# Modulated two-branch attention block followed by a product-key expert layer

A Trainium2 kernel in Tile, and a series of changes to it. Each change is traced through the code, then its result is given.

The kernel processes 512 tokens in four blocks of 128: it derives modulation vectors from `ccol`, runs four pairs of stick-breaking heads and four pairs of sliding-window heads, and projects the group-normalised result into a residual layer norm. Large fp32 products are formed from float32r `hi` and `lo` parts, three matmuls per chunk. The expert layer picks sixteen keys per head with `top16`; token block 0 then fetches its expert rows, one per token at a time, by indirect DMA into `gat` tiles. Blocks 1 to 3 go through dense weights staged in `w_d`, with a loop over 128 expert slots that accumulates into six PSUM banks while `stash` holds activated scores 32 slots ahead. All buffers are pool tiles, and Tile derives the waits and the slot reuse from which instructions read and write them.

## The inputs

The reference program's inputs, by name, type and shape:

~~~text
x: float32 [1, 512, 1024]
c: float32 [1, 1024]
w_ada: float32 [1, 1024, 6144]
b_ada: float32 [1, 6144]
w_in: float32 [1, 1024, 2304]
swa_sinks: float32 [1, 8]
group_norm_a: float32 [1, 512]
group_norm_b: float32 [1, 512]
w_out: float32 [1, 1024, 1024]
ln1_g: float32 [1, 1024]
ln1_b: float32 [1, 1024]
peer_w_q: float32 [1, 1024, 2048]
peer_sub_keys: float32 [1, 8, 2, 128, 128]
peer_u: float32 [1, 16384, 1024]
peer_v: float32 [1, 16384, 1024]
ln2_g: float32 [1, 1024]
ln2_b: float32 [1, 1024]
~~~

## The kernel

This version passes the check below.

~~~python
import math
from contextlib import ExitStack
import concourse.bass as bass
import concourse.tile as tile
from concourse import mybir
from concourse._compat import with_exitstack
F32 = mybir.dt.float32
F32R = mybir.dt.float32r
BF16 = mybir.dt.bfloat16
I32 = mybir.dt.int32
U32 = mybir.dt.uint32
AF = mybir.ActivationFunctionType
OP = mybir.AluOpType
AX = mybir.AxisListType
PSUM = bass.MemoryType.PSUM
DRAM = bass.MemoryType.DRAM
P = 128
D = 1024
DC = 8
S = 512
TB = 4
HD = 64
NH = 8
NK = 128
TOPK = 16
NHP = 16
EPS = 1e-5
ALPHA = 2.0 ** 0.25
NEG = -1e30
LOWEST = -3.0e38
ND = 384
TG = 32
NTG = ND // TG
LOOK = 32
WR = 4
RING = 6
UNITS_A = 216
EARLY = 2
LATE = 5
CW = 80
STAIR = [(0, 1, 16, 0), (1, 1, 8, 16), (2, 1, 5, 24), (3, 1, 4, 32),
         (4, 1, 3, 40), (5, 3, 2, 48), (8, 8, 1, 72)]
def _d(nc, name, ap, eng=None):
    pass
@with_exitstack
def tile_block(ctx, tc, xr, xT, ccol, wada, bcol, brow, wqk, wv, sinks, gncol, wout,
               ln1c, ln1r, wq, keys, u_rows, uT, v_rows, ln2r, out):
    nc = tc.nc
    V, A, G, T = nc.vector, nc.scalar, nc.gpsimd, nc.tensor
    const = ctx.enter_context(tc.tile_pool(name="const", bufs=1))
    keep = ctx.enter_context(tc.tile_pool(name="keep", bufs=1))
    dram = ctx.enter_context(tc.tile_pool(name="dram", bufs=1, space=DRAM))
    wsp = ctx.enter_context(tc.tile_pool(name="wsp", bufs=2))
    small = ctx.enter_context(tc.tile_pool(name="small", bufs=2))
    x1_d = dram.tile([S, D], F32, name="x1_d")
    w_d = dram.tile([NTG, P, NK * TG], F32, name="w_d")
    ones = const.tile([P, P], F32, name="ones")
    V.memset(ones, 1.0)
    ident = const.tile([P, P], F32, name="ident")
    G.affine_select(out=ident, in_=ones, pattern=[[1, P]], compare_op=OP.is_equal, fill=0.0,
                    base=0, channel_multiplier=-1)
    iota = const.tile([P, NK], F32, name="iota")
    G.iota(iota, pattern=[[1, NK]], base=0, channel_multiplier=0, allow_small_or_imprecise_dtypes=True)
    iota16 = const.tile([P, P, TOPK], BF16, name="iota16")
    G.iota(iota16, pattern=[[0, P], [1, TOPK]], base=0, channel_multiplier=0, allow_small_or_imprecise_dtypes=True)
    gate2 = keep.tile([P, D], F32, name="gate2")
    def split(src, hi, lo, eng=None):
        A.activation(hi, src, AF.Copy)
        (eng or V).tensor_tensor(lo, src, hi.bitcast(F32), op=OP.subtract)
    def load_split(src, shape, tag, pool, eng=None, rawtag=None, rawbufs=None):
        raw = pool.tile(shape, F32, name=f"{tag}raw", tag=rawtag or f"{tag}raw", bufs=rawbufs)
        nc.sync.dma_start(raw, src)
        hi = pool.tile(shape, F32R, name=f"{tag}hi", tag=f"{tag}hi")
        lo = pool.tile(shape, F32R, name=f"{tag}lo", tag=f"{tag}lo")
        split(raw, hi, lo, eng)
        return hi, lo
    def rsqrt(y, var, tmp):
        v, t = tmp
        V.tensor_scalar(v, var, EPS, None, op0=OP.add)
        A.activation(y, v, AF.Ln)
        A.activation(y, y, AF.Exp, scale=-0.5)
        V.tensor_tensor(t, y, y, op=OP.mult)
        V.tensor_tensor(t, t, v, op=OP.mult)
        V.tensor_scalar(t, t, -0.5, 1.5, op0=OP.mult, op1=OP.add)
        V.tensor_tensor(y, y, t, op=OP.mult)
    def layer_norm_core(r, xn, pool, nm, eng=None):
        st = pool.tile([P, 2, 6], F32, name=f"{nm}st")
        for i in range(2):
            V.bn_stats(out=st[:, i, :], in_=r[:, i * 512:(i + 1) * 512])
        mv = pool.tile([P, 2], F32, name=f"{nm}mv")
        V.bn_aggr(out=mv, in_=st)
        rs = pool.tile([P, 1], F32, name=f"{nm}rs")
        tm = pool.tile([P, 2], F32, name=f"{nm}tm")
        rsqrt(rs, mv[:, 1:2], [tm[:, 0:1], tm[:, 1:2]])
        if eng is None:
            V.tensor_scalar(xn, r, mv[:, 0:1], rs, op0=OP.subtract, op1=OP.mult)
        else:
            nb = pool.tile([P, 1], F32, name=f"{nm}nb")
            V.scalar_tensor_tensor(nb, mv[:, 0:1], -1.0, rs, op0=OP.mult, op1=OP.mult)
            A.activation(xn, r, AF.Identity, scale=rs, bias=nb)
    with ExitStack() as front:
        fc = front.enter_context(tc.tile_pool(name="fc", bufs=1, side="right", reuse_waits="tile"))
        fa_cm = tc.tile_pool(name="fa", bufs=2, side="right")
        fa = fa_cm.__enter__()
        fw_cm = tc.tile_pool(name="fw", bufs=2)
        fw = fw_cm.__enter__()
        ps_cm = tc.tile_pool(name="psf", bufs=2, space=PSUM)
        ps = ps_cm.__enter__()
        cc = fc.tile([P, DC], F32, name="cc")
        nc.sync.dma_start(cc, ccol)
        bc = fc.tile([P, 48], F32, name="bc")
        nc.sync.dma_start(bc, bcol)
        silu = fc.tile([P, DC], F32, name="silu")
        A.activation(silu, cc, AF.Exp, scale=-1.0)
        V.tensor_scalar(silu, silu, 1.0, None, op0=OP.add)
        V.reciprocal(silu, silu)
        V.tensor_tensor(silu, silu, cc, op=OP.mult)
        adac = fc.tile([P, 48], F32, name="adac")
        def ada_acc(g):
            acc = fa.tile([P, D], F32, name="acc", bufs=1)
            for q in range(4):
                w = fa.tile([P, 2, D], F32, name="wa", tag="big", bufs=4)
                nc.sync.dma_start(w, wada[g, :, q * 2 * D:(q + 1) * 2 * D].rearrange("p (c n) -> p c n", c=2))
                for i in range(2):
                    dc = q * 2 + i
                    if dc == 0:
                        V.tensor_scalar(acc, w[:, i], silu[:, 0:1], None, op0=OP.mult)
                    else:
                        V.scalar_tensor_tensor(acc, w[:, i], silu[:, dc:dc + 1], acc, op0=OP.mult, op1=OP.add)
            return acc
        def ada_cols(g):
            acc = ada_acc(g)
            p = ps.tile([P, 512], F32, name="adap", tag="m", bufs=1)
            for dc in range(DC):
                T.matmul(p[:, dc:dc + 1], acc[:, dc * P:(dc + 1) * P], ones[:, 0:1], start=True, stop=True,
                         skip_group_check=True)
            V.tensor_tensor(adac[:, g * 8:g * 8 + 8], p[:, :DC], bc[:, g * 8:g * 8 + 8], op=OP.add)
        def ada_rows(g, dst, i):
            acc = ada_acc(g)
            bb = fa.tile([P, D], F32, name="bb", bufs=1)
            nc.sync.dma_start(bb, brow[i:i + 1, :].to_broadcast([P, D]))
            for h in range(2):
                p = ps.tile([P, 512], F32, name="adap", tag="m", bufs=1)
                T.matmul(p, ones, acc[:, h * 512:(h + 1) * 512], start=True, stop=True)
                V.tensor_tensor(dst[:, h * 512:(h + 1) * 512], p, bb[:, h * 512:(h + 1) * 512], op=OP.add)
        hhi = fc.tile([P, DC, S], F32R, name="hhi")
        hlo = fc.tile([P, DC, S], F32R, name="hlo")
        ada_cols(0)
        ada_cols(1)
        oT = fw.tile([P, DC, S], F32, name="oT", bufs=1)
        xts = []
        for dc in range(DC):
            xt = oT[:, dc]
            nc.sync.dma_start(xt, xT[:, dc * S:(dc + 1) * S])
            xts.append(xt)
        sc1 = fc.tile([P, DC], F32, name="sc1")
        V.tensor_scalar(sc1, adac[:, 8:16], 1.0, None, op0=OP.add)
        for dc in range(DC):
            xt = xts[dc]
            if dc % 2:
                A.activation(xt, xt, AF.Identity, scale=sc1[:, dc:dc + 1], bias=adac[:, dc:dc + 1])
            else:
                V.tensor_scalar(xt, xt, sc1[:, dc:dc + 1], adac[:, dc:dc + 1], op0=OP.mult, op1=OP.add)
            split(xt, hhi[:, dc], hlo[:, dc])
        def proj_chunk(i, nm):
            hi, lo = load_split(wqk[i].rearrange("p (c n) -> p c n", c=DC), [P, DC, P], "u", wsp)
            p = ps.tile([P, S], F32, name="pj", tag="m", bufs=1)
            for dc in range(DC):
                for n, (a, b) in enumerate(((hi, hhi), (hi, hlo), (lo, hhi))):
                    T.matmul(p, a[:, dc], b[:, dc], start=(dc == 0 and n == 0), stop=(dc == DC - 1 and n == 2))
            o = fw.tile([P, S], F32, name=nm, tag=nm)
            A.activation(o, p, AF.Copy, scale=0.125 if nm[0] == "q" else 1.0)
            return o
        vr = fw.tile([P, TB, 640], F32, name="vr", bufs=1)
        def proj_v():
            for half in range(2):
                raw = fa.tile([P, DC, 320], F32, name="vwraw", tag="big", bufs=4)
                nc.sync.dma_start(raw, wv[:, half].rearrange("p (c n) -> p c n", c=DC))
                hi = fa.tile([P, DC, 320], F32R, name="vwhi", tag="big", bufs=4)
                lo = fa.tile([P, DC, 320], F32R, name="vwlo", tag="big", bufs=4)
                split(raw, hi, lo)
                for tb in range(TB):
                    p = ps.tile([P, S], F32, name="pj", tag="m", bufs=1)
                    t = slice(tb * P, (tb + 1) * P)
                    for dc in range(DC):
                        for n, (a, b) in enumerate(((hhi, hi), (hhi, lo), (hlo, hi))):
                            T.matmul(p[:, :320], a[:, dc, t], b[:, dc], start=(dc == 0 and n == 0),
                                     stop=(dc == DC - 1 and n == 2))
                    A.activation(vr[:, tb, half * 320:(half + 1) * 320], p[:, :320], AF.Copy)
        negtri = fw.tile([P, P], F32, name="negtri", bufs=1)
        negone = fw.tile([P, P], F32, name="negone", bufs=1)
        V.memset(negone, -1.0)
        G.affine_select(out=negtri, in_=negone, pattern=[[-1, P]], compare_op=OP.is_ge, fill=0.0,
                        base=0, channel_multiplier=1)
        ZO = {0: 0, 1: 512, 3: 896, 2: 1024}
        ZW = 1280
        def causal(t):
            v3 = t.rearrange("p (a b) -> p a b", b=512)[:, :, :P] if t.shape[1] % 512 == 0 else None
            assert v3 is not None
            G.affine_select(out=v3, in_=v3, pattern=[[0, 3], [1, P]], compare_op=OP.is_gt, fill=0.0,
                            base=0, channel_multiplier=-1)
            G.affine_select(out=t[:, 896:1024], in_=t[:, 896:1024], pattern=[[1, P]], compare_op=OP.is_gt, fill=0.0,
                            base=0, channel_multiplier=-1)
        def finish_o(o, c):
            A.activation(oT[:, c], o, AF.Copy)
            g = c // 4
            if c % 4 == 0:
                A.activation(sqa[:, g], o, AF.Square)
                return
            sq = fw.tile([P, S], F32, name="sq")
            A.activation(sq, o, AF.Square)
            G.tensor_tensor(sqa[:, g], sqa[:, g], sq, op=OP.add)
        sqa = fw.tile([P, 2, S], F32, name="sqa", bufs=1)
        def sb_pair(j, qt, kt):
            o = ps.tile([P, S], F32, name="oacc", tag="o")
            for r in range(2):
                rs = slice(r * HD, (r + 1) * HD)
                z = ps.tile([P, 1536], F32, name="z", tag="z", bufs=1)
                for kb in range(TB):
                    n = S - kb * P
                    T.matmul(z[:, ZO[kb]:ZO[kb] + n], kt[rs, kb * P:(kb + 1) * P], qt[rs, kb * P:],
                             start=(kb != 3), stop=False, skip_group_check=True)
                e = fw.tile([P, 1536], F32, name="e", bufs=3)
                A.activation(e[:, :ZW], z[:, :ZW], AF.Abs)
                A.activation(e[:, :ZW], e[:, :ZW], AF.Exp, scale=-1.0)
                A.activation(e[:, :ZW], e[:, :ZW], AF.Ln, bias=1.0)
                sp = e
                V.scalar_tensor_tensor(sp[:, :ZW], z[:, :ZW], 0.0, e[:, :ZW], op0=OP.max, op1=OP.add)
                causal(sp)
                for kb in range(TB):
                    n = S - kb * P
                    T.matmul(z[:, ZO[kb]:ZO[kb] + n], negtri, sp[:, ZO[kb]:ZO[kb] + n], start=False,
                             stop=(kb == 3), skip_group_check=True)
                    for k2 in range(kb + 1, TB):
                        n2 = S - k2 * P
                        T.matmul(z[:, ZO[kb] + n - n2:ZO[kb] + n], negone, sp[:, ZO[k2]:ZO[k2] + n2],
                                 start=False, stop=(k2 == 3), skip_group_check=True)
                a = e
                A.activation(a[:, :ZW], z[:, :ZW], AF.Exp)
                causal(a)
                h = 2 * j + r
                for kb in range(TB):
                    n = S - kb * P
                    T.matmul(o[rs, kb * P:], vr[:, kb, 128 + h * HD:128 + (h + 1) * HD], a[:, ZO[kb]:ZO[kb] + n],
                             start=(kb == 0), stop=(kb == 3), skip_group_check=True)
            finish_o(o, 4 + j)
        sink = fw.tile([P, NH], F32, name="sink", bufs=1)
        nc.sync.dma_start(sink, sinks.to_broadcast([P, NH]))
        dist = fw.tile([P, 2 * P], F32, name="dist", bufs=1)
        G.iota(dist, pattern=[[-1, 2 * P]], base=P, channel_multiplier=1, allow_small_or_imprecise_dtypes=True)
        def swa_pair(j, qt, kt):
            prs = fw.tile([P, TB, 2, 2 * P], F32, name="prs", bufs=1)
            nm = small.tile([P, TB, 2], F32, name="nm")
            den = small.tile([P, TB, 2], F32, name="den")
            bias = fw.tile([P, 2, 2 * P], F32, name="bias", bufs=1)
            for r in range(2):
                h = j + 4 * r
                V.tensor_scalar(bias[:, r], dist, -(2.0 ** (-(h + 1.0))), None, op0=OP.mult)
            for keep_op, base, cm, st in ((OP.is_ge, P, 1, -1), (OP.is_gt, 0, -1, 1)):
                G.affine_select(out=bias, in_=bias, pattern=[[0, 2], [st, 2 * P]], compare_op=keep_op, fill=NEG,
                                base=base, channel_multiplier=cm)
            for qh in range(2):
                for r in range(2):
                    h = j + 4 * r
                    rs = slice(r * HD, (r + 1) * HD)
                    z = ps.tile([P, 2, 2 * P], F32, name="zs", tag="s")
                    for q2 in range(2):
                        qb = 2 * qh + q2
                        k0 = P if qb == 0 else 0
                        T.matmul(z[:, q2, k0:], qt[rs, qb * P:(qb + 1) * P],
                                 kt[rs, (qb - 1) * P + k0:(qb + 1) * P], start=True, stop=True, skip_group_check=True)
                    for q2 in range(2):
                        qb = 2 * qh + q2
                        k0 = P if qb == 0 else 0
                        V.tensor_tensor_reduce(out=prs[:, qb, r, k0:], in0=z[:, q2, k0:], in1=bias[:, r, k0:],
                                               scale=1.0, scalar=sink[:, h:h + 1], op0=OP.add, op1=OP.max,
                                               accum_out=nm[:, qb, r:r + 1])
            V.tensor_scalar(nm, nm, -1.0, None, op0=OP.mult)
            es = small.tile([P, TB, 2], F32, name="es")
            for r in range(2):
                h = j + 4 * r
                V.tensor_scalar(es[:, :, r], nm[:, :, r], sink[:, h:h + 1], None, op0=OP.add)
            A.activation(es, es, AF.Exp)
            for qb in range(TB):
                k0 = P if qb == 0 else 0
                for r in range(2):
                    A.activation(prs[:, qb, r, k0:], prs[:, qb, r, k0:], AF.Exp, bias=nm[:, qb, r:r + 1],
                                 accum_out=den[:, qb, r:r + 1])
            V.tensor_tensor(den, den, es, op=OP.add)
            V.reciprocal(den, den)
            for qb in range(TB):
                k0 = P if qb == 0 else 0
                for r in range(2):
                    V.tensor_scalar(prs[:, qb, r, k0:], prs[:, qb, r, k0:], den[:, qb, r:r + 1], None, op0=OP.mult)
            o = ps.tile([P, S], F32, name="oacc", tag="o")
            for r in range(2):
                blocks = [(qb, kb) for qb in range(TB) for kb in ((qb - 1, qb) if qb else (qb,))]
                for n0 in (0, 4):
                    part = blocks[n0:n0 + 4]
                    w = len(part) * P
                    pt = ps.tile([P, 512], F32, name="pt", tag="s")
                    for n, (qb, kb) in enumerate(part):
                        c0 = P if kb == qb else 0
                        T.transpose(pt[:, n * P:(n + 1) * P], prs[:, qb, r, c0:c0 + P], ident)
                    pts = fw.tile([P, 512], F32, name="pts")
                    A.activation(pts[:, :w], pt[:, :w], AF.Copy)
                    for n, (qb, kb) in enumerate(part):
                        T.matmul(o[r * HD:(r + 1) * HD, qb * P:(qb + 1) * P], vr[:, kb, r * HD:(r + 1) * HD],
                                 pts[:, n * P:(n + 1) * P], start=(n == 0 and n0 == 0), stop=(n0 == 4 and n == 2),
                                 skip_group_check=True)
            finish_o(o, j)
        gate1 = fc.tile([P, D], F32, name="gate1")
        q0, k0 = proj_chunk(0, "q"), proj_chunk(1, "k")
        proj_v()
        ka, qa = proj_chunk(8, "ka"), proj_chunk(9, "qa")
        for j in range(4):
            sb_pair(j, q0, k0)
            if j < 3:
                q0, k0 = proj_chunk(2 * j + 2, "q"), proj_chunk(2 * j + 3, "k")
            swa_pair(j, qa, ka)
            if j < 3:
                qa = proj_chunk(10 + j, "qa")
            if j == 0:
                ada_rows(2, gate1, 0)
            elif j == 1:
                ada_cols(3)
            elif j == 2:
                ada_cols(4)
                ada_rows(5, gate2, 1)
        _d(nc, "adac", adac[:, 0:16])
        _d(nc, "gate1", gate1)
        _d(nc, "gate2", gate2)
        _d(nc, "vr", vr)
        _d(nc, "oT", oT)
        gn = fc.tile([P, DC], F32, name="gn")
        nc.sync.dma_start(gn, gncol)
        ohi, olo = hhi, hlo
        for g in (1, 0):
            p = ps.tile([P, S], F32, name="ssp", tag="m", bufs=1)
            T.matmul(p, ones, sqa[:, g], start=True, stop=True)
            ms = fw.tile([P, 3, S], F32, name="ms", tag="e", bufs=3)
            rst = fw.tile([P, 3, S], F32, name="rst", tag="e", bufs=3)
            A.activation(ms[:, 0], p, AF.Copy, scale=1.0 / 512)
            rsqrt(rst[:, 0], ms[:, 0], [ms[:, 1], ms[:, 2]])
            for c in range(4 * g, 4 * g + 4):
                V.scalar_tensor_tensor(oT[:, c], oT[:, c], gn[:, c:c + 1], rst[:, 0], op0=OP.mult, op1=OP.mult)
                split(oT[:, c], ohi[:, c], olo[:, c])
        ps_cm.__exit__(None, None, None)
        ps = front.enter_context(tc.tile_pool(name="psc", bufs=2, space=PSUM, reuse_waits="tile"))
        fw_cm.__exit__(None, None, None)
        fa_cm.__exit__(None, None, None)
        hk = ctx.enter_context(tc.tile_pool(name="hk", bufs=1, reuse_waits="tile"))
        fo = front.enter_context(tc.tile_pool(name="fo", bufs=1, side="right", reuse_waits="tile"))
        h2hi = hk.tile([P, DC, S], F32R, name="h2hi")
        h2lo = hk.tile([P, DC, S], F32R, name="h2lo")
        h2row = hk.tile([P, D], F32, name="h2row")
        wo = []
        for c in range(DC):
            raw = wsp.tile([P, D], F32, name="uraw", tag="uraw")
            nc.sync.dma_start(raw, wout[c])
            hi = fo.tile([P, D], F32R, name=f"wohi{c}")
            lo = fo.tile([P, D], F32R, name=f"wolo{c}")
            split(raw, hi, lo)
            wo.append((hi, lo))
        lng = fo.tile([P, D], F32, name="lng")
        nc.sync.dma_start(lng, ln1r[0:1, :].to_broadcast([P, D]))
        lnb = fo.tile([P, D], F32, name="lnb")
        nc.sync.dma_start(lnb, ln1r[1:2, :].to_broadcast([P, D]))
        l1c = fo.tile([P, 2 * DC], F32, name="l1c")
        nc.sync.dma_start(l1c, ln1c)
        sc2 = fo.tile([P, DC], F32, name="sc2")
        V.tensor_scalar(sc2, adac[:, 32:40], 1.0, None, op0=OP.add)
        ca = fo.tile([P, DC], F32, name="ca")
        cb = fo.tile([P, DC], F32, name="cb")
        V.tensor_tensor(ca, l1c[:, :DC], sc2, op=OP.mult)
        V.tensor_tensor(cb, l1c[:, DC:], sc2, op=OP.mult)
        V.tensor_tensor(cb, cb, adac[:, 24:32], op=OP.add)
        for tb in (1, 2, 3, 0):
            t = slice(tb * P, (tb + 1) * P)
            z = ps.tile([P, D], F32, name="zm")
            for n_c, c in enumerate((4, 5, 6, 7, 0, 1, 2, 3)):
                hi, lo = wo[c]
                for h in range(2):
                    d = slice(h * 512, (h + 1) * 512)
                    for n, (a, b) in enumerate(((ohi, hi), (ohi, lo), (olo, hi))):
                        T.matmul(z[:, d], a[:, c, t], b[:, d], start=(n_c == 0 and n == 0),
                                 stop=(n_c == DC - 1 and n == 2), skip_group_check=True)
            xrow = fo.tile([P, D], F32, name="xrow", bufs=2)
            nc.sync.dma_start(xrow, xr[t, :])
            r = fo.tile([P, D], F32, name="r", bufs=2)
            V.tensor_tensor(r, z[:, :D], gate1, op=OP.mult)
            V.scalar_tensor_tensor(r, xrow, ALPHA, r, op0=OP.mult, op1=OP.add)
            layer_norm_core(r, r, small, "l1")
            x1 = fo.tile([P, D], F32, name="x1")
            G.tensor_tensor(x1, r, lng, op=OP.mult)
            G.tensor_tensor(x1, x1, lnb, op=OP.add)
            nc.sync.dma_start(x1_d[t, :], x1)
            zt = ps.tile([P, D], F32, name="zt")
            h2 = fo.tile([P, DC, P], F32, name="h2")
            for c in range(DC):
                T.transpose(zt[:, c * P:(c + 1) * P], r[:, c * P:(c + 1) * P], ident)
            for c in range(DC):
                if c % 2:
                    A.activation(h2[:, c], zt[:, c * P:(c + 1) * P], AF.Identity, scale=ca[:, c:c + 1],
                                 bias=cb[:, c:c + 1])
                else:
                    V.tensor_scalar(h2[:, c], zt[:, c * P:(c + 1) * P], ca[:, c:c + 1], cb[:, c:c + 1],
                                    op0=OP.mult, op1=OP.add)
            split(h2, h2hi[:, :, t], h2lo[:, :, t])
            if tb == 0:
                zr = ps.tile([P, D], F32, name="zr", tag="zt")
                for c in range(DC):
                    T.transpose(zr[:, c * P:(c + 1) * P], h2[:, c], ident)
                A.activation(h2row, zr[:, :D], AF.Copy)
        _d(nc, "h2row", h2row)
        _d(nc, "h2hi", h2hi.bitcast(F32))
    mid = ctx.enter_context(tc.tile_pool(name="mid", bufs=1, reuse_waits="tile"))
    ring = ctx.enter_context(tc.tile_pool(name="ring", bufs=LOOK, reuse_waits="tile"))
    ps = ctx.enter_context(tc.tile_pool(name="psm", bufs=1, space=PSUM, reuse_waits="tile"))
    idx = mid.tile([P, P], I32, name="idx")
    hd = mid.tile([P, P], F32, name="hd")
    cf = mid.tile([P, P], F32, name="cf")
    g0k = mid.tile([P, P], F32, name="g0k")
    y0 = mid.tile([P, D], F32, name="y0")
    mw_cm = tc.tile_pool(name="mw", bufs=2, reuse_waits="tile")
    mw = mw_cm.__enter__()
    def bank(tag, nm, shape=(P, 512), bufs=None):
        return ps.tile(list(shape), F32, name=nm, tag=tag, bufs=bufs)
    kt = mw.tile([P, NHP, NK], F32, name="kt", tag="stage", bufs=2)
    nc.sync.dma_start(kt, keys.rearrange("p (a n) -> p a n", a=NHP))
    tsv = mw.tile([P, TB, NHP, TOPK], F32, name="tsv", bufs=1)
    tsi = mw.tile([P, TB, NHP, TOPK], U32, name="tsi", bufs=1)
    bsv = mw.tile([P, TB, NH, TOPK], F32, name="bsv", bufs=1)
    bsp = mw.tile([P, TB, NH, TOPK], U32, name="bsp", bufs=1)
    def top16(src, scratch, vals, idx):
        V.max(out=vals[:, 0:8], in_=src)
        V.max_index(out=idx[:, 0:8], in_max=vals[:, 0:8], in_values=src)
        V.match_replace(out=scratch, in_to_replace=vals[:, 0:8], in_values=src, imm_value=LOWEST)
        V.max(out=vals[:, 8:16], in_=scratch)
        V.max_index(out=idx[:, 8:16], in_max=vals[:, 8:16], in_values=scratch)
    stash = {}
    def u_slot(s):
        hi, lo = load_split(uT[s].rearrange("p (c n) -> p c n", c=DC), [P, DC, P], "u", wsp)
        p = bank("h", "ph", bufs=2)
        for dc in range(DC):
            for n, (a, b) in enumerate(((hi, h2hi), (hi, h2lo), (lo, h2hi))):
                T.matmul(p[:, :ND], a[:, dc], b[:, dc, P:], start=(dc == 0 and n == 0),
                         stop=(dc == DC - 1 and n == 2))
        st = ring.tile([P, ND], F32, name="stash")
        A.activation(st, p[:, :ND], AF.Gelu_apprx_tanh)
        stash[s] = st
    for s in range(EARLY):
        u_slot(s)
    for hp in range(NHP):
        hi, lo = load_split(wq[hp].rearrange("p (c n) -> p c n", c=DC), [P, DC, P], "u", wsp, G)
        p = bank("h", "pq", bufs=2)
        for dc in range(DC):
            for n, (a, b) in enumerate(((hi, h2hi), (hi, h2lo), (lo, h2hi))):
                T.matmul(p, a[:, dc], b[:, dc], start=(dc == 0 and n == 0), stop=(dc == DC - 1 and n == 2))
        qt = mw.tile([P, S], F32, name="qt")
        A.activation(qt, p, AF.Copy)
        p2 = bank(f"y{hp % 2}", "psc")
        for tb in range(TB):
            T.matmul(p2[:, tb * P:(tb + 1) * P], qt[:, tb * P:(tb + 1) * P], kt[:, hp], start=True, stop=True,
                     skip_group_check=True)
        sc = mw.tile([P, TB, NK], F32, name="sc")
        A.activation(sc, p2.rearrange("p (a n) -> p a n", a=TB), AF.Copy)
        for tb in range(TB):
            scr = mw.tile([P, NK], F32, name="scr")
            top16(sc[:, tb], scr, tsv[:, tb, hp], tsi[:, tb, hp])
        if hp % 2:
            h = hp // 2
            cand = mw.tile([P, TB, CW], F32, name="cand")
            G.memset(cand, LOWEST)
            for a, na, nb, o in STAIR:
                st = 8 if na == 3 else nb
                c = cand[:, :, o:o + na * st].rearrange("p t (a b) -> p t a b", b=st)[:, :, :, :nb]
                V.tensor_tensor(c, tsv[:, :, hp - 1, a:a + na, None].to_broadcast([P, TB, na, nb]),
                                tsv[:, :, hp, None, 0:nb].to_broadcast([P, TB, na, nb]), op=OP.add)
            for tb in range(TB):
                scr = mw.tile([P, CW], F32, name="scr2")
                top16(cand[:, tb], scr, bsv[:, tb, h], bsp[:, tb, h])
    def lookup(dst, sel, table):
        oh = mw.tile([P, P, TOPK], BF16, name="oh", bufs=1)
        V.tensor_tensor(oh, iota16, sel[:, :, None].to_broadcast([P, P, TOPK]), op=OP.is_equal)
        o4 = oh.rearrange("p (h k) a -> p h k a", h=NH)
        V.tensor_tensor(o4, o4, table[:, :, None, :].to_broadcast([P, NH, TOPK, TOPK]), op=OP.mult)
        w = TOPK // 2
        while w >= 1:
            o = oh[:, :, :w] if w > 1 else dst[:, :, None]
            V.tensor_tensor(o, oh[:, :, :w], oh[:, :, w:2 * w], op=OP.add)
            w //= 2
    def level2(tb):
        bs, pos = bsv[:, tb], bsp[:, tb].rearrange("p h k -> p (h k)")
        tmp = lambda nm, dt=F32: mw.tile([P, P], dt, name=nm, bufs=1)
        pf, m1, m2, mk, d = tmp("pf"), tmp("m1"), tmp("m2"), tmp("mk"), tmp("d")
        mi, bi = tmp("mi", U32), tmp("bi", U32)
        ab = mw.tile([P, 2, P], BF16, name="ab")
        V.tensor_copy(pf, pos)
        V.tensor_scalar(m1, pf, 16.0, None, op0=OP.is_ge)
        V.tensor_scalar(m2, pf, 72.0, None, op0=OP.is_ge)
        V.tensor_scalar(mk, m1, -8.0, 15.0, op0=OP.mult, op1=OP.add)
        V.scalar_tensor_tensor(mi, m2, -7.0, mk, op0=OP.mult, op1=OP.add)
        V.tensor_tensor(bi, pos, mi, op=OP.bitwise_and)
        V.tensor_copy(ab[:, 1], bi)
        V.tensor_tensor(d, pf, ab[:, 1], op=OP.subtract)
        V.tensor_scalar(mk, m2, 0.875, 0.125, op0=OP.mult, op1=OP.add)
        V.tensor_tensor(d, d, mk, op=OP.mult)
        V.tensor_tensor(d, d, m1, op=OP.subtract)
        V.scalar_tensor_tensor(ab[:, 0], m2, -63.0, d, op0=OP.mult, op1=OP.add)
        tib = mw.tile([P, NHP, TOPK], BF16, name="tib")
        V.tensor_copy(tib, tsi[:, tb])
        tb4 = tib.rearrange("p (h e) k -> p h e k", e=2)
        i1 = mw.tile([P, P], F32, name="i1")
        i2 = mw.tile([P, P], F32, name="i2")
        lookup(i1, ab[:, 0], tb4[:, :, 0])
        lookup(i2, ab[:, 1], tb4[:, :, 1])
        g = mw.tile([P, NH, TOPK], F32, name="g")
        V.tensor_tensor(g, bs, bs[:, :, 0:1].to_broadcast([P, NH, TOPK]), op=OP.subtract)
        A.activation(g, g, AF.Exp)
        gs = mw.tile([P, NH], F32, name="gs")
        V.tensor_reduce(gs, g, axis=AX.X, op=OP.add)
        V.reciprocal(gs, gs)
        V.tensor_tensor(g, g, gs[:, :, None].to_broadcast([P, NH, TOPK]), op=OP.mult)
        _d(nc, f"i1_{tb}", i1)
        _d(nc, f"i2_{tb}", i2)
        _d(nc, f"g_{tb}", g)
        return i1, i2, g.rearrange("p h k -> p (h k)")
    groups = ND // 4
    for tb in range(1, TB):
        i1, i2, g = level2(tb)
        p = bank(f"y{tb % 2}", "ptr")
        tr = mw.tile([P, 4, P], F32, name="tr")
        for n, t in enumerate((i1, i2, g)):
            T.transpose(p[:, n * P:(n + 1) * P], t, ident)
        A.activation(tr[:, 0:3], p[:, :384].rearrange("p (a n) -> p a n", a=3), AF.Copy)
        A.activation(tr[:, 3], p[:, P:2 * P], AF.Copy, scale=-1.0)
        for tq in range(4):
            tg = (tb - 1) * 4 + tq
            stage = mw.tile([P, NK, TG], F32, name="stage", tag="stage", bufs=2)
            for t4 in range(TG // 4):
                p = bank(f"y{2 + t4 % 4}", "pw")
                t = tq * TG + t4 * 4
                o1 = mw.tile([P, 4, NK], F32, name="o1", bufs=2)
                oa = mw.tile([P, 2, NK], F32, name="oa", bufs=2)
                op = mw.tile([P, 2, NK], F32, name="op", bufs=2)
                for k in range(4):
                    V.tensor_scalar(o1[:, k], iota, tr[:, 0, t + k:t + k + 1], tr[:, 2, t + k:t + k + 1],
                                    op0=OP.is_equal, op1=OP.mult)
                for k in range(2):
                    G.tensor_scalar(op[:, k], iota, tr[:, 1, t + k:t + k + 1], None, op0=OP.is_equal)
                    A.activation(oa[:, k], iota, AF.Abs, bias=tr[:, 3, t + 2 + k:t + 3 + k])
                A.activation(oa, oa, AF.Relu, scale=-1.0, bias=1.0)
                for k in range(4):
                    T.matmul(p[:, k * P:(k + 1) * P], op[:, k] if k < 2 else oa[:, k - 2], o1[:, k], start=True,
                             stop=True, skip_group_check=True)
                A.activation(stage[:, :, t4 * 4:t4 * 4 + 4], p.rearrange("p (k n) -> p n k", k=4), AF.Copy)
                n = (tg * TG) // 4 + t4 + 1
                while len(stash) < EARLY + n * (LOOK - EARLY - LATE) // groups:
                    u_slot(len(stash))
            nc.sync.dma_start(w_d[tg].rearrange("p (n t) -> p n t", t=TG), stage)
    i1, i2, g0 = level2(0)
    V.scalar_tensor_tensor(idx, i1, float(NK), i2, op0=OP.mult, op1=OP.add)
    V.tensor_copy(g0k, g0)
    mw_cm.__exit__(None, None, None)
    mw = ctx.enter_context(tc.tile_pool(name="mv", bufs=2, reuse_waits="tile"))
    def gather(rows, k):
        t = mw.tile([P, D], F32, name="gat", bufs=RING)
        G.indirect_dma_start(out=t, out_offset=None, in_=rows,
                             in_offset=bass.IndirectOffsetOnAxis(ap=idx[:, k:k + 1], axis=0))
        return t
    def unit(n):
        if n < P:
            t = gather(u_rows, n)
            scr = mw.tile([P, D], F32, name="gscr", bufs=1)
            V.tensor_tensor_reduce(out=scr, in0=t, in1=h2row, scale=1.0, scalar=0.0, op0=OP.mult, op1=OP.add,
                                   accum_out=hd[:, n:n + 1])
            return
        if n == P:
            A.activation(cf, hd, AF.Gelu_apprx_tanh)
            V.tensor_tensor(cf, cf, g0k, op=OP.mult)
        k = n - P
        t = gather(v_rows, k)
        if k == 0:
            V.tensor_scalar(y0, t, cf[:, 0:1], None, op0=OP.mult)
        else:
            V.scalar_tensor_tensor(y0, t, cf[:, k:k + 1], y0, op0=OP.mult, op1=OP.add)
    ybank = None
    wt = None
    gn_done = 0
    while len(stash) < LOOK:
        u_slot(len(stash))
    for s in range(LOOK, NK + LOOK):
        if s < NK:
            u_slot(s)
        i = s - LOOK
        if ybank is None:
            ybank = [[bank(f"y{2 * b + h}", f"yb{b}{h}") for h in range(2)] for b in range(3)]
        if i % WR == 0:
            wt = mw.tile([P, NTG, WR, TG], F32, name="wt")
            nc.sync.dma_start(wt.rearrange("p g r t -> p g (r t)"),
                              w_d[:, :, i * TG:(i + WR) * TG].rearrange("g p n -> p g n"))
        hi, lo = load_split(v_rows[i * P:(i + 1) * P, :], [P, D], "v", mw, None, "gat", RING)
        gt = mw.tile([P, NTG, TG], F32, name="gt")
        V.tensor_tensor(gt, stash.pop(i).rearrange("p (a t) -> p a t", t=TG), wt[:, :, i % WR, :], op=OP.mult)
        gt = gt.rearrange("p a t -> p (a t)")
        ghi = mw.tile([P, ND], F32R, name="ghi")
        glo = mw.tile([P, ND], F32R, name="glo")
        split(gt, ghi, glo)
        for b in range(3):
            t = slice(b * P, (b + 1) * P)
            for n, (x, y) in enumerate(((ghi, hi), (ghi, lo), (glo, hi))):
                for h in range(2):
                    T.matmul(ybank[b][h], x[:, t], y[:, h * 512:(h + 1) * 512], start=(i == 0 and n == 0),
                             stop=(i == NK - 1 and n == 2))
        want = UNITS_A * (i + 1) // (NK - LOOK) if i < NK - LOOK else UNITS_A + (256 - UNITS_A) * (i + 1 - NK + LOOK) // LOOK
        while gn_done < want:
            unit(gn_done)
            gn_done += 1
    lng = mw.tile([P, D], F32, name="lng2", bufs=1)
    nc.sync.dma_start(lng, ln2r[0:1, :].to_broadcast([P, D]))
    lnb = mw.tile([P, D], F32, name="lnb2", bufs=1)
    nc.sync.dma_start(lnb, ln2r[1:2, :].to_broadcast([P, D]))
    for tb in (0, 1, 2, 3):
        t = slice(tb * P, (tb + 1) * P)
        x1 = mw.tile([P, D], F32, name="x1b", tag="gat", bufs=RING)
        nc.sync.dma_start(x1, x1_d[t, :])
        r = mw.tile([P, D], F32, name="r2", tag="gat", bufs=RING)
        if tb == 0:
            V.tensor_tensor(r, y0, gate2, op=OP.mult)
        else:
            for h in range(2):
                d = slice(h * 512, (h + 1) * 512)
                V.tensor_tensor(r[:, d], ybank[tb - 1][h], gate2[:, d], op=OP.mult)
        V.scalar_tensor_tensor(r, x1, ALPHA, r, op0=OP.mult, op1=OP.add)
        layer_norm_core(r, r, small, "l2", A)
        e = V if tb == 3 else G
        e.tensor_tensor(r, r, lng, op=OP.mult)
        e.tensor_tensor(r, r, lnb, op=OP.add)
        nc.sync.dma_start(out[t, :], r)
def _layouts(i):
    import numpy as np
    f = {k: np.asarray(a) for k, a in i.items()}
    cc = np.ascontiguousarray
    def chunks(w):
        n = w.shape[1] // P
        return cc(w.reshape(DC, P, n, P).transpose(2, 1, 0, 3)).reshape(n, P, DC * P)
    w_in = f["w_in"][0]
    qa, ka, va = w_in[:, :512], w_in[:, 512:640], w_in[:, 640:768]
    qb, kb, vb = w_in[:, 768:1280], w_in[:, 1280:1792], w_in[:, 1792:2304]
    order = [h for j in range(4) for h in (j, j + 4)]
    cols = np.concatenate([np.arange(h * HD, (h + 1) * HD) for h in order])
    pieces = []
    for j in range(4):
        pieces += [qb[:, j * P:(j + 1) * P], kb[:, j * P:(j + 1) * P]]
    pieces += [ka, qa[:, cols]]
    wv = np.concatenate([va, vb], 1)
    rows = np.concatenate([cols, np.arange(512, 1024)])
    gn = np.concatenate([f["group_norm_a"][0], f["group_norm_b"][0]])[rows]
    x = f["x"][0]
    u = f["peer_u"][0]
    return [
        ("xr", x),
        ("xT", x.T.reshape(DC, P, S).transpose(1, 0, 2).reshape(P, DC * S)),
        ("ccol", f["c"][0].reshape(DC, P).T),
        ("wada", f["w_ada"][0].reshape(DC, P, 6, D).transpose(2, 1, 0, 3).reshape(6, P, DC * D)),
        ("bcol", f["b_ada"][0].reshape(48, P).T),
        ("brow", f["b_ada"][0].reshape(6, D)[[2, 5]]),
        ("wqk", chunks(np.concatenate(pieces, 1))),
        ("wv", wv.reshape(DC, P, 2, 320).transpose(1, 2, 0, 3).reshape(P, 2, DC * 320)),
        ("sinks", f["swa_sinks"].reshape(1, NH)),
        ("gncol", gn.reshape(DC, P).T),
        ("wout", f["w_out"][0][rows].reshape(DC, P, D)),
        ("ln1c", np.concatenate([f["ln1_g"].reshape(DC, P).T, f["ln1_b"].reshape(DC, P).T], 1)),
        ("ln1r", np.concatenate([f["ln1_g"], f["ln1_b"]], 0)),
        ("wq", chunks(f["peer_w_q"][0])),
        ("keys", f["peer_sub_keys"][0].reshape(NHP, NK, P).transpose(2, 0, 1).reshape(P, NHP * NK)),
        ("u_rows", u),
        ("uT", u.reshape(NK, P, DC, P).transpose(0, 3, 2, 1).reshape(NK, P, DC * P)),
        ("v_rows", f["peer_v"][0]),
        ("ln2r", np.concatenate([f["ln2_g"], f["ln2_b"]], 0)),
    ]
def kernel(**inputs):
    import numpy as _np
    import concourse.bacc as _bacc
    import concourse.tile as _tile
    from concourse import mybir as _mybir
    from concourse.bass_utils import run_bass_kernel_spmd as _run
    nc = _bacc.Bacc("TRN2", target_bir_lowering=False, num_devices=1)
    arrays, args = {}, []
    for name, a in _layouts(inputs):
        a = _np.ascontiguousarray(a)
        arrays[f"in_{name}_dram"] = a
        args.append(nc.dram_tensor(f"in_{name}_dram", a.shape, _mybir.dt.from_np(a.dtype), kind="ExternalInput").ap())
    out = nc.dram_tensor("out_0_dram", (S, D), F32, kind="ExternalOutput").ap()
    args.append(out)
    with _tile.TileContext(nc) as tc:
        tile_block(tc, *args)
    r = _run(nc, [arrays], core_ids=[0])
    return r.results[0]["out_0_dram"].reshape(1, S, D)
~~~

## The check

Each version is built for the chip and then run in the instruction-level simulator with its race detector on. The run must end, and the outputs must be finite and agree with the reference within bounds. A version can fail by a data race (a PSUM bank conflict among them), a semaphore race, a deadlock, NaN or inf, wrong values, a read of memory that it has not written, or a refusal by the build. The simulator fills memory that was never written with NaN and refuses most reads of bytes that still belong to an earlier tile. Tile gives a tile its slot at its first write; tiles of one tag take their slots in the order in which the code first writes them, while other ready work may be reordered; a deadlock over slots is found when the kernel is built.

## Change 1, to the kernel above

~~~diff
--- before.py
+++ after.py
@@ -52,6 +52,7 @@
     dram = ctx.enter_context(tc.tile_pool(name="dram", bufs=1, space=DRAM))
     wsp = ctx.enter_context(tc.tile_pool(name="wsp", bufs=2))
     small = ctx.enter_context(tc.tile_pool(name="small", bufs=2))
+    A.preload_act_table_set("natural_log_exp_and_others")
     x1_d = dram.tile([S, D], F32, name="x1_d")
     w_d = dram.tile([NTG, P, NK * TG], F32, name="w_d")
     ones = const.tile([P, P], F32, name="ones")
@@ -490,8 +491,11 @@
             o = oh[:, :, :w] if w > 1 else dst[:, :, None]
             V.tensor_tensor(o, oh[:, :, :w], oh[:, :, w:2 * w], op=OP.add)
             w //= 2
+    gall = mw.tile([P, TB, NH, TOPK], F32, name="gall", bufs=1)
+    V.tensor_tensor(gall, bsv, bsv[:, :, :, 0:1].to_broadcast([P, TB, NH, TOPK]), op=OP.subtract)
+    A.activation(gall, gall, AF.Exp)
     def level2(tb):
-        bs, pos = bsv[:, tb], bsp[:, tb].rearrange("p h k -> p (h k)")
+        pos = bsp[:, tb].rearrange("p h k -> p (h k)")
         tmp = lambda nm, dt=F32: mw.tile([P, P], dt, name=nm, bufs=1)
         pf, m1, m2, mk, d = tmp("pf"), tmp("m1"), tmp("m2"), tmp("mk"), tmp("d")
         mi, bi = tmp("mi", U32), tmp("bi", U32)
@@ -515,9 +519,7 @@
         i2 = mw.tile([P, P], F32, name="i2")
         lookup(i1, ab[:, 0], tb4[:, :, 0])
         lookup(i2, ab[:, 1], tb4[:, :, 1])
-        g = mw.tile([P, NH, TOPK], F32, name="g")
-        V.tensor_tensor(g, bs, bs[:, :, 0:1].to_broadcast([P, NH, TOPK]), op=OP.subtract)
-        A.activation(g, g, AF.Exp)
+        g = gall[:, tb]
         gs = mw.tile([P, NH], F32, name="gs")
         V.tensor_reduce(gs, g, axis=AX.X, op=OP.add)
         V.reciprocal(gs, gs)
~~~

The change preloads the `natural_log_exp_and_others` activation table at the start, and computes the shifted exponentials of all four token blocks once into `gall`, so that `level2` normalises `gall[:, tb]` in place. Two things are to be checked: whether `bsv` holds the final top scores of every block and head when `gall` is computed from it, and whether `gall` fits in `mw` beside that pool's other tiles.

`top16` writes `bsv[:, tb, h]` under `if hp % 2:`. `hp` runs from 0 to 15, so `h` takes 0 to 7 and `tb` takes 0 to 3: 32 slices, each filled in columns 0:8 and then 8:16. The subtraction into `gall` stands after that loop and reads all of `bsv`, so Tile orders it behind all 32 slices, and the `Exp` behind it. `level2` then reduces and rescales only `gall[:, tb]`. It is called once for each of 1, 2, 3 and 0, so no block is normalised twice.

`gall` takes 4 * 8 * 16 * 4 bytes, or 2 KiB, in one buffer, and the two 512-byte buffers of `g` go away. `mw` grows from 80.7 to 81.7 KiB. Beside it stand `const` 5.5, `keep` 4, `wsp` 24, `hk` 36, `mid` 6 and `ring` 48 KiB, together 123.5, and the tiles of `small`, at most 48 bytes each. The Trainium skill's page "SBUF — State Buffer" gives 208 usable KiB, so 84.5 KiB less those few tiles holds `mw`. The preload names no tile, so no slot changes hands.

Verdict: it passes the check.

Result: the version passed the check.

## Change 2, on top of change 1

This one passes the check and is taken as given; later changes start from it.

~~~diff
--- before.py
+++ after.py
@@ -33,8 +33,8 @@
 NTG = ND // TG
 LOOK = 32
 WR = 4
-RING = 6
-UNITS_A = 216
+RING = 4
+UNITS_A = 236
 EARLY = 2
 LATE = 5
 CW = 80
@@ -587,42 +587,96 @@
             V.tensor_scalar(y0, t, cf[:, 0:1], None, op0=OP.mult)
         else:
             V.scalar_tensor_tensor(y0, t, cf[:, k:k + 1], y0, op0=OP.mult, op1=OP.add)
-    ybank = None
-    wt = None
-    gn_done = 0
-    while len(stash) < LOOK:
-        u_slot(len(stash))
-    for s in range(LOOK, NK + LOOK):
+    ybank = [[bank(f"y{2 * b + h}", f"yb{b}{h}") for h in range(2)] for b in range(3)]
+    uraw, vraw, uop, vop, gop, wts = {}, {}, {}, {}, {}, {}
+    def load_u(s):
         if s < NK:
-            u_slot(s)
-        i = s - LOOK
-        if ybank is None:
-            ybank = [[bank(f"y{2 * b + h}", f"yb{b}{h}") for h in range(2)] for b in range(3)]
-        if i % WR == 0:
-            wt = mw.tile([P, NTG, WR, TG], F32, name="wt")
-            nc.sync.dma_start(wt.rearrange("p g r t -> p g (r t)"),
-                              w_d[:, :, i * TG:(i + WR) * TG].rearrange("g p n -> p g n"))
-        hi, lo = load_split(v_rows[i * P:(i + 1) * P, :], [P, D], "v", mw, None, "gat", RING)
-        gt = mw.tile([P, NTG, TG], F32, name="gt")
-        V.tensor_tensor(gt, stash.pop(i).rearrange("p (a t) -> p a t", t=TG), wt[:, :, i % WR, :], op=OP.mult)
-        gt = gt.rearrange("p a t -> p (a t)")
-        ghi = mw.tile([P, ND], F32R, name="ghi")
-        glo = mw.tile([P, ND], F32R, name="glo")
-        split(gt, ghi, glo)
+            uraw[s] = wsp.tile([P, D], F32, name="uraw", tag="uraw")
+            nc.sync.dma_start(uraw[s], uT[s])
+    def load_v(i):
+        if i < NK:
+            vraw[i] = mw.tile([P, D], F32, name="vraw", bufs=3)
+            nc.sync.dma_start(vraw[i], v_rows[i * P:(i + 1) * P, :])
+    def load_w(c):
+        if c < NK // WR:
+            w = mw.tile([P, NTG, WR, TG], F32, name="wt")
+            nc.sync.dma_start(w.rearrange("p g r t -> p g (r t)"),
+                              w_d[:, :, c * WR * TG:(c + 1) * WR * TG].rearrange("g p n -> p g n"))
+            wts[c] = w
+    def hilo(pool, shape, nm):
+        return (pool.tile(shape, F32R, name=f"{nm}hi", tag=f"{nm}hi"), pool.tile(shape, F32R, name=f"{nm}lo", tag=f"{nm}lo"))
+    def prep(i, units):
+        units = list(units)
+        gs = None
+        if i < NK:
+            g = mw.tile([P, NTG, TG], F32, name="gt")
+            V.tensor_tensor(g, stash.pop(i).rearrange("p (a t) -> p a t", t=TG), wts[i // WR][:, :, i % WR, :], op=OP.mult)
+            g = g.rearrange("p a t -> p (a t)")
+            gs = gop[i] = hilo(mw, [P, ND], "g")
+            A.activation(gs[0], g, AF.Copy)
+        s = i + LOOK
+        if s < NK:
+            r = uraw.pop(s).rearrange("p (c n) -> p c n", c=DC)
+            uop[s] = hilo(wsp, [P, DC, P], "u")
+            split(r, *uop[s])
+        if gs:
+            V.tensor_tensor(gs[1], g, gs[0].bitcast(F32), op=OP.subtract)
+            vop[i] = hilo(mw, [P, D], "v")
+            split(vraw.pop(i), *vop[i])
+        for n in units:
+            unit(n)
+    def u_mm(s):
+        hi, lo = uop.pop(s)
+        p = bank("h", "ph", bufs=2)
+        for dc in range(DC):
+            for n, (a, b) in enumerate(((hi, h2hi), (hi, h2lo), (lo, h2hi))):
+                T.matmul(p[:, :ND], a[:, dc], b[:, dc, P:], start=(dc == 0 and n == 0),
+                         stop=(dc == DC - 1 and n == 2))
+        stash[s] = ring.tile([P, ND], F32, name="stash")
+        return p
+    def v_mm(i):
+        (hi, lo), (ghi, glo) = vop.pop(i), gop.pop(i)
         for b in range(3):
             t = slice(b * P, (b + 1) * P)
             for n, (x, y) in enumerate(((ghi, hi), (ghi, lo), (glo, hi))):
                 for h in range(2):
                     T.matmul(ybank[b][h], x[:, t], y[:, h * 512:(h + 1) * 512], start=(i == 0 and n == 0),
                              stop=(i == NK - 1 and n == 2))
-        want = UNITS_A * (i + 1) // (NK - LOOK) if i < NK - LOOK else UNITS_A + (256 - UNITS_A) * (i + 1 - NK + LOOK) // LOOK
-        while gn_done < want:
-            unit(gn_done)
-            gn_done += 1
+    def units_to(i):
+        if i < NK - LOOK:
+            return UNITS_A * (i + 1) // (NK - LOOK)
+        return UNITS_A + (256 - UNITS_A) * (i + 1 - NK + LOOK) // LOOK
+    while len(stash) < LOOK:
+        u_slot(len(stash))
+    man = tc.manual_schedule()
+    man.__enter__()
+    load_w(0)
+    load_u(LOOK)
+    load_v(0)
+    load_u(LOOK + 1)
+    load_v(1)
+    load_v(2)
+    load_w(1)
+    prep(0, [])
+    done = 0
+    for i in range(NK):
+        load_u(i + LOOK + 2)
+        load_v(i + 3)
+        if i % WR == WR - 1:
+            load_w(i // WR + 2)
+        p = u_mm(i + LOOK) if i + LOOK < NK else None
+        v_mm(i)
+        want = units_to(i)
+        prep(i + 1, range(done, want))
+        done = want
+        if p is not None:
+            A.activation(stash[i + LOOK], p[:, :ND], AF.Gelu_apprx_tanh)
+    man.__exit__(None, None, None)
     lng = mw.tile([P, D], F32, name="lng2", bufs=1)
     nc.sync.dma_start(lng, ln2r[0:1, :].to_broadcast([P, D]))
     lnb = mw.tile([P, D], F32, name="lnb2", bufs=1)
     nc.sync.dma_start(lnb, ln2r[1:2, :].to_broadcast([P, D]))
+    A.preload_act_table_set("natural_log_exp_and_others")
     for tb in (0, 1, 2, 3):
         t = slice(tb * P, (tb + 1) * P)
         x1 = mw.tile([P, D], F32, name="x1b", tag="gat", bufs=RING)
~~~

## Change 3, on top of change 2

~~~diff
--- before.py
+++ after.py
@@ -33,8 +33,8 @@
 NTG = ND // TG
 LOOK = 32
 WR = 4
-RING = 4
-UNITS_A = 236
+RING = 6
+UNITS_A = 216
 EARLY = 2
 LATE = 5
 CW = 80
~~~

The change gives the `gat` tag six buffers in place of four and lowers `UNITS_A` from 236 to 216, which moves some gather units to the last 32 iterations. Two things are to be checked: whether the `mv` pool, with six `gat` slots beside its `vraw` and `wt`, fits in SBUF beside `ring` and `hk`, and whether `units_to` still issues all 256 units exactly once, in order.

A [P, D] fp32 tile is 4 KiB per partition, so six `gat` slots take 24 KiB. The rest of `mv` is `gscr` 4, three `vraw` 12, two `wt` 12, `gt` 3, `ghi` and `glo` 6, `vhi` and `vlo` 16, and `lng2` with `lnb2` 8 KiB: 61 KiB. The pool needs 85 KiB.

Still open beside it are `const` 5.5, `keep` 4, `wsp` 24, `hk` 36 (`h2hi`, `h2lo`, `h2row`), `mid` 6 and `ring` 32 * 1.5 = 48 KiB, together 123.5 KiB. The Trainium skill's page "SBUF — State Buffer" leaves 208 KiB per partition after the descriptor scratch. That is 84.5 KiB before the tiles of `small` are counted, and 85 KiB does not fit.

`units_to` reaches 216 at i = 95 and then grows by 40 * (i - 95) // 32, to 256 at i = 127. `range(done, want)` followed by `done = want` hands out units 0 to 255 once each, in order. That place holds, but `mv` cannot be placed, so the kernel cannot be built.

Verdict: the build refuses it.

Result: the version was refused by the build.

~~~text
ValueError: Not enough space for pool "mv" with 85 kb per partition, max_allocated=0 in MemoryType.SB. There was 83.46875 kb per partition left
  Pool allocated at kernel.py:568
  line 754, in kernel: tile_block(tc, *args)
~~~

## Change 4, on top of change 2

~~~diff
--- before.py
+++ after.py
@@ -328,30 +328,41 @@
             elif j == 2:
                 ada_cols(4)
                 ada_rows(5, gate2, 1)
+                fa_cm.__exit__(None, None, None)
+                fwo = front.enter_context(tc.tile_pool(name="fwo", bufs=1, side="right", reuse_waits="tile"))
         _d(nc, "adac", adac[:, 0:16])
         _d(nc, "gate1", gate1)
         _d(nc, "gate2", gate2)
         _d(nc, "vr", vr)
         _d(nc, "oT", oT)
-        gn = fc.tile([P, DC], F32, name="gn")
-        nc.sync.dma_start(gn, gncol)
         ohi, olo = hhi, hlo
-        for g in (1, 0):
-            p = ps.tile([P, S], F32, name="ssp", tag="m", bufs=1)
-            T.matmul(p, ones, sqa[:, g], start=True, stop=True)
-            ms = fw.tile([P, 3, S], F32, name="ms", tag="e", bufs=3)
-            rst = fw.tile([P, 3, S], F32, name="rst", tag="e", bufs=3)
-            A.activation(ms[:, 0], p, AF.Copy, scale=1.0 / 512)
-            rsqrt(rst[:, 0], ms[:, 0], [ms[:, 1], ms[:, 2]])
-            for c in range(4 * g, 4 * g + 4):
-                V.scalar_tensor_tensor(oT[:, c], oT[:, c], gn[:, c:c + 1], rst[:, 0], op0=OP.mult, op1=OP.mult)
-                split(oT[:, c], ohi[:, c], olo[:, c])
+        rst = fc.tile([P, 2, TB], F32, name="rst")
+        rtm = fc.tile([P, 2, 2, TB], F32, name="rtm")
+        p = ps.tile([P, S], F32, name="ssp", tag="m", bufs=1)
+        for g in range(2):
+            for tb in range(TB):
+                T.matmul(p[:, 4 * g + tb:4 * g + tb + 1], sqa[:, g, tb * P:(tb + 1) * P], ones[:, 0:1], start=True,
+                         stop=True, skip_group_check=True)
+        A.activation(rst, p[:, :2 * TB].rearrange("p (g t) -> p g t", g=2), AF.Copy, scale=1.0 / 512)
+        rsqrt(rst, rst, [rtm[:, 0], rtm[:, 1]])
+        wo = [None] * DC
+        def load_wo(c, pool):
+            raw = wsp.tile([P, D], F32, name="uraw", tag="uraw")
+            nc.sync.dma_start(raw, wout[c])
+            wo[c] = (pool.tile([P, D], F32R, name=f"wohi{c}"), pool.tile([P, D], F32R, name=f"wolo{c}"))
+            split(raw, *wo[c])
+        ORDER = (4, 5, 6, 7, 0, 1, 2, 3)
+        for c in ORDER[:6]:
+            load_wo(c, fwo)
+        for c in ORDER:
+            split(oT[:, c], ohi[:, c], olo[:, c])
         ps_cm.__exit__(None, None, None)
-        ps = front.enter_context(tc.tile_pool(name="psc", bufs=2, space=PSUM, reuse_waits="tile"))
+        ps = front.enter_context(tc.tile_pool(name="psc", bufs=3, space=PSUM, reuse_waits="tile"))
         fw_cm.__exit__(None, None, None)
-        fa_cm.__exit__(None, None, None)
         hk = ctx.enter_context(tc.tile_pool(name="hk", bufs=1, reuse_waits="tile"))
         fo = front.enter_context(tc.tile_pool(name="fo", bufs=1, side="right", reuse_waits="tile"))
+        for c in ORDER[6:]:
+            load_wo(c, fo)
         h2hi = hk.tile([P, DC, S], F32R, name="h2hi")
         h2lo = hk.tile([P, DC, S], F32R, name="h2lo")
         h2row = hk.tile([P, D], F32, name="h2row")
~~~

The change computes the group-norm factors `rst` per token column, loads six `wout` chunks early into `fwo`, splits `oT` directly, and gives `psc` three buffers. Two things are to be checked: whether the `zm` and `zt` tiles of `psc` fit in the eight PSUM banks, and whether `gn` and `rst` are each applied once between the raw `oT` and the output projection's result `r`.

`zm` is [P, D] in fp32, 4 KiB per partition. The Trainium skill's page "PSUM — Partial Sum Buffer" gives 2 KiB to a bank, so one `zm` takes two banks. `zt` has the same shape, and `zr` shares its tag. `psc` therefore holds two tags of two banks each, and `bufs=3` asks for 2 * 2 * 3 = 12 banks. `ps_cm.__exit__(None, None, None)` has just freed the front pool, so all eight banks are free, and 12 still do not fit: 24 KiB against 16.

At the second place the load of `gn` is deleted, and `split(oT[:, c], ohi[:, c], olo[:, c])` takes `oT` raw. `rst` is computed but no later line reads it: `r` is still `z[:, :D]` times `gate1`. Both factors are applied zero times, which would give wrong values.

A third fault is the remaining `wo = []` loop, which puts all eight chunks in `fo` while `fwo` stays open: 48 + 96 KiB, with `hk` 36, `fc` 36 and `wsp` 24, exceeds SBUF's 208. `psc` alone is enough for a refusal, and nothing runs before the build ends, so the wrong values are never computed.

Verdict: the build refuses it.

Result: the version was refused by the build.

~~~text
ValueError: Not enough space for pool "psc" with 24 kb per partition, max_allocated=0 in MemoryType.PSUM. There was 8 banks left
  Pool allocated at kernel.py:360
  line 765, in kernel: tile_block(tc, *args)
~~~
